# A change to a kernel

A Trainium2 kernel in raw Bass. Each change is traced through the code before it is run; then its result is given, and at the end why.

## The inputs

From the reference program:

~~~python
D_MODEL = 1024
BATCH = 1
SEQ = 256
DEPTH = 2
N_HEADS = 16
HEAD_DIM = D_MODEL // N_HEADS
N_MIXERS = 2
DILATED_GROUPS = ((128, 1), (512, 4), (2048, 16))
N_DIL_GROUPS = len(DILATED_GROUPS)
N_KV_HEADS = 4
Q_PER_KV = N_HEADS // N_KV_HEADS
Q_BLOCK = 128
GRID_W = 64
ROPE_THETA = 10000.0
D_FF = (7 * D_MODEL) // 2
N_EXPERTS = 8
TOP_K = 2
N_MOD = 6
EPS = 1e-6
NEG_INF = -1e30
kernel_name = 'hybrid_dilated_axial_moe_encoder'
_drawn_inputs = setup_inputs
def setup_inputs(seed: int = 0) -> dict:
    key = jax.random.key(seed)
    ks = jax.random.split(key, 18)
    f32 = jnp.float32
    D = D_MODEL
    def nrm(k, shape, fan_in):
        return jax.random.normal(k, shape, f32) * (fan_in ** -0.5)
    return {
        'x': jax.random.normal(ks[0], (BATCH, SEQ, D), f32),
        'c': jax.random.normal(ks[1], (BATCH, D), f32),
        'mod_w': nrm(ks[2], (DEPTH, D, N_MOD * D), D),
        'mod_b': 0.02 * jax.random.normal(ks[3], (DEPTH, N_MOD * D), f32),
        'norm_g': 1.0 + 0.02 * jax.random.normal(ks[4], (DEPTH, 4, D), f32),
        'l0_w_in': nrm(ks[5], (D, N_DIL_GROUPS * 3 * D), D),
        'l0_w_out': nrm(ks[6], (D, D), D),
        'l0_ffn_w_gate': nrm(ks[7], (D, D_FF), D),
        'l0_ffn_w_up': nrm(ks[8], (D, D_FF), D),
        'l0_ffn_w_down': nrm(ks[9], (D_FF, D), D_FF),
        'l1_w_in': nrm(ks[10], (D, D + 2 * N_KV_HEADS * HEAD_DIM), D),
        'l1_q_norm_g': 1.0 + 0.02 * jax.random.normal(ks[11], (HEAD_DIM,), f32),
        'l1_k_norm_g': 1.0 + 0.02 * jax.random.normal(ks[12], (HEAD_DIM,), f32),
        'l1_w_out': nrm(ks[13], (D, D), D),
        'l1_router_w': nrm(ks[14], (D, N_EXPERTS), D),
        'l1_exp_w_gate': nrm(ks[15], (N_EXPERTS, D, D_FF), D),
        'l1_exp_w_up': nrm(ks[16], (N_EXPERTS, D, D_FF), D),
        'l1_exp_w_down': nrm(ks[17], (N_EXPERTS, D_FF, D), D_FF),
    }
def setup_inputs(seed=0):
    import zlib
    import numpy as np
    out = dict(_drawn_inputs(seed))
    spreads = {}
    factors = {'l1_q_norm_g': 3.654, 'l1_k_norm_g': 3.653}
    for name, (base, spread) in spreads.items():
        noise = np.random.default_rng([zlib.crc32(name.encode()), seed]).standard_normal(out[name].shape)
        drawn = base * np.exp(spread * noise) if base else spread * noise
        out[name] = __import__('jax').numpy.asarray(drawn.astype(out[name].dtype))
    for name, factor in factors.items():
        out[name] = (out[name] * factor).astype(out[name].dtype)
    return out
~~~

## The kernel

This version passes the check below. Parts that the changes do not touch are left out, as marked.

~~~python
from contextlib import ExitStack
import numpy as np
import concourse.bass as bass
from concourse import mybir
F32 = mybir.dt.float32
F32R = mybir.dt.float32r
BF16 = mybir.dt.bfloat16
I32 = mybir.dt.int32
ALU = mybir.AluOpType
# ... lines 10 to 20 stand in the diff
NT = T // P
KC = D // P
NH = 16
DH = D // NH
NKV = 4
NG = 3
# ... lines 27 to 29 left out
NE = 8
NEXTRA = 3
NPASS = NE + NEXTRA
GRID_W = 64
EPS = 1e-6
BIG = 1e30
BANK = 512
# ... lines 37 to 45 left out
M_IN1 = M_FFN + 3 * NHALF
N_IN1 = 6
M_WO1 = M_IN1 + N_IN1
# ... lines 49 to 54 stand in the diff
    c = np.zeros((P, NCONST), np.float32)
    c[:, C_ID:C_ID + P] = np.eye(P)
    c[:, C_ONE:C_ONE + P] = 1.0
# ... lines 58 to 61 left out
    q = DH // 4
    freq = (np.float32(10000.0) ** (-np.arange(q, dtype=np.float32) / q)).astype(np.float32)
    for tt in range(NT):
        t = tt * P + np.arange(P)
        for n, pos in enumerate((t // GRID_W, t % GRID_W)):
            ang = pos.astype(np.float32)[:, None] * freq[None]
            at = C_COS + tt * DH + n * 2 * q
            c[:, at:at + q] = c[:, at + q:at + 2 * q] = np.cos(ang)
            at = C_SIN + tt * DH + n * 2 * q
            c[:, at:at + q] = -np.sin(ang)
            c[:, at + q:at + 2 * q] = np.sin(ang)
        dist = np.abs(t[:, None] - np.arange(T)[None]).astype(np.float32)
        for g, dil in enumerate(DILATIONS):
            seen = (dist % dil == 0) & (dist <= SIDE * dil)
            at = C_DIST + (tt * NG + g) * T
            c[:, at:at + T] = 16 * np.where(seen, dist, np.float32(BIG))
    return c
def slope(h):
    return float(np.exp2(np.float32(-8.0 * (h + 1) / NH)))
def build(nc, dram, out):
    ctx = ExitStack()
    with ctx:
        def sb(name, shape, dt=F32):
            return ctx.enter_context(nc.sbuf_tensor(name, shape, dt))
        def sem(name):
            return ctx.enter_context(nc.semaphore(name))
# ... lines 88 to 90 left out
        mraw = [sb(f"mraw{i}", [P, D]) for i in range(MRAW)]
        acc = sb("acc", [P, D])
        xs = sb("xs", [P, NT, D])
        xo = sb("xo", [P, NT, D])
# ... lines 95 to 97 left out
        gb = sb("gb", [P, D])
        cst = sb("cst", [P, NCONST])
# ... lines 100 to 108 left out
        gq = sb("gq", [P, 2, DH])
        zb = sb("zb", [P, BANK], BF16)
        arena = sb("arena", [P, 13056])
        rows = arena[:, 11776:12032].rearrange("p (a c) -> p a c", a=2)
        ht = arena[:, 0:KC * T].rearrange("p (k t) -> p k t", k=KC)
        dg = arena[:, 2048:3072]
        QT = arena[:, 0:3072].rearrange("p (g j t) -> p g j t", g=NG, j=4)
        KT = arena[:, 3072:6144].rearrange("p (g j t) -> p g j t", g=NG, j=4)
        V0 = arena[:, 6144:9216].rearrange("p (t g c) -> p t g c", t=NT, g=NG)
        SB = arena[:, 9216:11520].rearrange("p (b k) -> p b k", b=3)
# ... lines 119 to 132 stand in the diff
        hlo = sb("hlo", [P, BANK], F32R)
        yacc = arena[:, 4096:6144].rearrange("p (t c) -> p t c", t=NT)
        ye = arena[:, 6144:7168]
        xg = arena[:, 7168:8192].rearrange("p (k t) -> p k t", k=KC)
        Sel = arena[:, 8192:8448].rearrange("p (t s) -> p t s", t=NT)
        Sg = arena[:, 8448:8704].rearrange("p (t s) -> p t s", t=NT)
        SgT = arena[:, 8704:8960]
        rt = arena[:, 8960:9600]
# ... lines 141 to 148 left out
        R = {name: 16 * n for n, name in enumerate((
# ... lines 150 to 154 left out
        ident = cst[:, C_ID:C_ID + P]
        ones = cst[:, C_ONE:C_ONE + P]
        upper = cst[:, C_UP:C_UP + P]
        iota = cst[:, C_IOTA:C_IOTA + P]
# ... lines 159 to 164 stand in the diff
        hi_done = sem("hi_done")
        lo_done = sem("lo_done")
        w_used = sem("w_used")
        mod_landed = [sem(f"mod_landed{i}") for i in range(MRAW)]
        mod_used = sem("mod_used")
# ... lines 170 to 177 left out
        hroot = sem("hroot")
# ... lines 179 to 187 left out
        gb_done = sem("gb_done")
# ... lines 189 to 208 left out
        in1_evac = sem("in1_evac")
        rope = sem("rope")
# ... lines 211 to 217 left out
        sg_done = sem("sg_done")
        cur_done = sem("cur_done")
        selT = sem("selT")
        selT_e = sem("selT_e")
        gath = sem("gath")
        xg_done = sem("xg_done")
        ye_done = sem("ye_done")
        scat = sem("scat")
        y_add = sem("y_add")
# ... lines 227 to 234 left out
        def norm_of(k, post):
            at = ((k // 2) * 4 + (k % 2) * 2 + post) * KC
            return vcol[:, at:at + KC]
# ... lines 238 to 241 left out
        def _(sp):
            def fetch(s, rr, src, dims):
                waits(sp, lo_done, s - RAW + 1 + 6 * rr)
                k, n = dims
                sp.dma_start(raw[s % RAW][:, :].rearrange("p (k n) -> p k n", k=k), src).then_inc(landed[s % RAW], 16)
# ... lines 247 to 250 left out
            w_in = dram["l0_w_in"]
            def qkv_group(half, g, rr):
                for n in range(3):
# ... lines 254 to 259 stand in the diff
            with sp.Fori(0, NG) as g:
                qkv_group(1, g, g + NG)
            for k in range(4):
                fetch(M_WO0 + k, 0, rows_of(dram["l0_w_out"], 256 * k), (2, D))
            def gate_up(h, s, rr):
                fetch(s, rr, columns(dram["l0_ffn_w_gate"], h * 256), (KC, 256))
                fetch(s + 1, rr, columns(dram["l0_ffn_w_up"], h * 256), (KC, 256))
            def down(h, s, rr):
                fetch(s, rr, rows_of(dram["l0_ffn_w_down"], h * 256), (2, D))
            gate_up(0, M_FFN, 0)
            with sp.Fori(0, (NHALF - 2) // 2) as i:
# ... lines 271 to 276 left out
            for k in range(N_IN1):
                fetch(M_IN1 + k, 0, columns(dram["l1_w_in"], 256 * k), (KC, 256))
            for k in range(4):
                fetch(M_WO1 + k, 0, rows_of(dram["l1_w_out"], 256 * k), (2, D))
            def expert_half(name, e, k, c0):
                return dram[name][bass.ds(e, 1), 512 * k:512 * k + 512, bass.ds(c0, 512)].rearrange(
                    "a (k p) c -> p (a k) c", p=P)
            def e_gate_up(e, i, s, rr):
                for w, name in enumerate(("l1_exp_w_gate", "l1_exp_w_up")):
                    for k in range(2):
                        fetch(s + 2 * w + k, rr, expert_half(name, e, k, i * 512), (4, 512))
            def e_down(e, i, s, rr):
                for k in range(2):
                    fetch(s + k, rr, dram["l1_exp_w_down"][bass.ds(e, 1), bass.ds(i * 512 + 256 * k, 256), :]
                          .rearrange("a (k p) c -> p (a k) c", p=P), (2, D))
            def expert_pass(e, rr):
                e_gate_up(e, 0, M_MOE, rr)
                with sp.Fori(1, NF) as i:
# ... lines 295 to 298 left out
            sp.wait_ge(routed, 1)
            npass = sp.value_load(ids[0:1, NPASS + 1:NPASS + 2], min_val=NE, max_val=NPASS)
            with sp.Fori(1, npass) as p:
                e = sp.value_load(ids[0:1, bass.ds(p, 1)], min_val=0, max_val=NE - 1)
                expert_pass(e, NF * p)
            for k in range(SPL):
                fetch(M_MOE + k, NF * npass, expert_half("l1_exp_w_gate", 0, 0, 0), (4, 512))
            sp.wait_ge(x_new, 8)
            sp.dma_start(out.rearrange("b (t p) d -> p (b t) d", p=P), xs[:, :, :]).then_inc(stored, 16)
            sp.wait_ge(stored, 16)
        @block.gpsimd
        def _(pool):
            def fetch_vector(layer, v):
                for kc in range(KC):
                    waits(pool, mod_used, 48 * layer + 8 * v + kc - MRAW + 1)
                    src = dram["mod_w"][layer, kc * P:(kc + 1) * P, bass.ds(v * D, D)]
# ... lines 315 to 321 left out
        def _(act):
# ... lines 323 to 326 left out
            def squares(c, srcs):
                for tt in range(NT):
                    act.activation(xo[:, tt, :], srcs[tt], ACT.Square,
                                   accum_out=ss[:, c, tt:tt + 1]).then_inc(sq_done, 1)
                act.wait_ge(rs_done, 2 * c + 1)
                act.activation(rstd[:, c, :], rms[:, c, :], ACT.Sqrt).then_inc(sqrt_done, 1)
# ... lines 333 to 343 left out
                        act.wait_ge(ht_done, 4 * k + q + 1)
                        act.activation(ahi[:, 2 * q:2 * q + 2, :], ht[:, 2 * q:2 * q + 2, :],
                                       ACT.Copy).then_inc(ahi_done, 1)
# ... lines 347 to 361 stand in the diff
            squares(0, [xs[:, tt, :] for tt in range(NT)])
            for s in range(SPL):
                high(s)
            modulated(0)
            with act.Fori(0, 2) as half:
                for k in range(N_QKV_HALF):
# ... lines 368 to 370 left out
                    if n == 0:
                        ins = act.activation(QT[:, g, 2 * c:2 * c + 2, :], src, ACT.Copy, scale=float(DH) ** -0.5)
# ... lines 373 to 393 left out
            def mixer_out(at, m, sub, pairs):
# ... lines 395 to 432 left out
            act.wait_ge(w_used, M_IN1)
            squares(3, [ps[:, 2 * tt * BANK:2 * (tt + 1) * BANK] for tt in range(NT)])
            before_channel(1)
# ... lines 436 to 447 stand in the diff
                if q < 4:
                    ins = act.activation(QT1[:, 2 * q:2 * q + 2, :], src, ACT.Copy, scale=float(DH) ** -0.5)
                else:
# ... lines 451 to 471 left out
            npass = act.value_load(ids[0:1, NPASS + 1:NPASS + 2], min_val=NE, max_val=NPASS)
# ... lines 473 to 491 left out
            with act.Fori(0, npass) as p:
# ... lines 493 to 502 left out
                act.activation(ye, ps[:, 0:2 * BANK], ACT.Copy).then_inc(ye_done, 1)
            gate_row(3)
            act.wait_ge(y_add, 5 + 4 * npass)
            squares(7, [yacc[:, tt, :] for tt in range(NT)])
        @block.tensor
        def _(pe):
            def ready(s, rr=0):
                pe.wait_ge(lo_done, s + 1 + 6 * rr)
            def products(dst, stat, mov, start, stop):
                pe.matmul(dst, stat[0], mov[0], start=start, stop=False, skip_group_check=True)
                pe.matmul(dst, stat[0], mov[1], start=False, stop=False, skip_group_check=True)
                return pe.matmul(dst, stat[1], mov[0], start=False, stop=stop, skip_group_check=True)
# ... lines 515 to 532 left out
            def transpose_stream(k, src_ready):
                src_ready()
                for q in range(4):
                    if q >= 2:
                        pe.wait_ge(ht_done, 4 * k + q - 1)
                    for j in range(2):
                        for tt in range(NT):
                            kc = 2 * q + j
                            ins = pe.transpose(bank(4 + q % 2, (2 * j + tt) * P, (2 * j + tt + 1) * P),
                                               xo[:, tt, kc * P:(kc + 1) * P], ident)
                    ins.then_inc(xT_done, 1)
            def column_sums(V, b=7):
                pe.wait_ge(mod_used, 8 * V + 8)
                waits(pe, mcol_done, V)
# ... lines 547 to 549 left out
            def spread_gate(sub):
                pe.wait_ge(dg_done, sub + 1)
                for kc in range(KC):
# ... lines 553 to 559 stand in the diff
            column_sums(1)
            transpose_stream(0, lambda: (pe.wait_ge(xn_done, 2), pe.wait_ge(cols, 1)))
            pe.wait_ge(alo_done, 4)
            with pe.Fori(0, 2) as half:
# ... lines 564 to 572 left out
                for t in range(19):
                    if t < 16:
# ... lines 575 to 580 left out
                        for g in range(NG):
                            at = 2 * (u % 2) * BANK + g * T
                            ins = pe.matmul(ps[:, at:at + T], QT[r:r + 64, g, jp, tt * P:tt * P + P],
# ... lines 584 to 587 left out
                    if 2 <= t <= 17:
# ... lines 589 to 593 left out
                        for c in range(2 * NG):
                            ins = pe.transpose(ps[:, 4 * BANK + c * P:4 * BANK + c * P + P],
                                               SB[:, u % 3, c * P:c * P + P], ident)
# ... lines 597 to 600 left out
                    if t >= 3:
# ... lines 602 to 611 left out
                        for c in range(2 * NG):
                            ins = pe.matmul(ps[r:r + DH, (6 + jp % 2) * BANK + tt * P:(6 + jp % 2) * BANK + tt * P + P],
                                            V0[:, c % 2, c // 2, j * DH:j * DH + DH], PT[:, u % 2, c * P:c * P + P],
# ... lines 615 to 618 left out
            def mixer_out(k, m, sub):
                pe.wait_ge(alo_done, 4 * (k + 1))
                for j in range(4):
                    ready(m + j)
                    for tt in range(NT):
                        for n in range(2):
                            for kk in range(2):
                                kc = 2 * j + kk
                                ins = products(bank(2 * tt + n), act_T(kc, tt * P, tt * P + P),
                                               weights(m + j, kk * D + n * BANK, kk * D + n * BANK + BANK),
# ... lines 629 to 637 left out
            def hidden_T(f, dense):
                pe.wait_ge(h_ready, f + 1)
                for fc in range(4):
                    at = (fc % 2 * 256 + fc // 2 * P) if dense else fc * P
# ... lines 642 to 673 left out
            for k in range(N_IN1):
                if k >= 2:
                    pe.wait_ge(in1_evac, k - 1)
                tokens_by_columns(k % 2, M_IN1 + k)
            pe.wait_ge(rope, ROPE_END)
            for q in range(6):
                if q >= 2:
                    pe.wait_ge(q1_evac, q - 1)
                for j in range(2):
                    i = 2 * q + j
                    for tt in range(NT):
                        ins = pe.transpose(bank(4 + q % 2, (2 * j + tt) * P, (2 * j + tt + 1) * P),
                                           t1[:, tt, i * P:i * P + P], ident)
                ins.then_inc(pt_done, 1)
            for t in range(19):
# ... lines 689 to 698 left out
                if 2 <= t <= 17:
# ... lines 700 to 703 left out
                    for c in range(4):
                        ins = pe.transpose(bank(4 + u % 2, c * P, c * P + P), P1[:, u % 3, c * P:c * P + P], ident)
# ... lines 706 to 709 left out
                if t >= 3:
# ... lines 711 to 716 left out
                    for r in range(2):
                        for tk in range(NT):
                            at = D + NKV * DH + i // 2 * DH
                            ins = pe.matmul(ps[64 * r:64 * r + DH, (6 + i % 2) * BANK + tt * P:
                                               (6 + i % 2) * BANK + tt * P + P],
                                            qkv[:, tk, at:at + DH], PT1[:, u % 2, (2 * r + tk) * P:(2 * r + tk + 1) * P],
# ... lines 723 to 736 left out
            for at, first, second in ((0, ones, ones), (NE, upper, None), (2 * NE, ones, upper)):
                pe.matmul(bank(7, at, at + NE), first, mask[0], start=True, stop=second is None)
                if second is not None:
                    ins = pe.matmul(bank(7, at, at + NE), second, mask[1], start=False, stop=True)
            ins.then_inc(counted, 1)
            pe.wait_ge(routed, 1)
            npass = pe.value_load(ids[0:1, NPASS + 1:NPASS + 2], min_val=NE, max_val=NPASS)
# ... lines 744 to 750 left out
            def expert_tiles(b, s, rr):
                for k in range(2):
                    ready(s + k, rr)
                    for kk in range(4):
                        kc = 4 * k + kk
# ... lines 756 to 767 stand in the diff
                rr = NF * p
# ... lines 769 to 785 stand in the diff
                    expert_tiles(4, M_MOE + 4, rr + i - 1)
                    hidden_T(f + i - 1, False)
                    expert_tiles(5, M_MOE + 6, rr + i - 1)
# ... lines 789 to 798 stand in the diff
                dve.wait_ge(hi_done, s + 1 + 6 * rr)
                waits(dve, w_used, s - SPL + 1 + 6 * rr)
                dve.tensor_tensor(wlo[s % SPL][:, :], raw[s % RAW][:, :], whi[s % SPL][:, :].bitcast(F32),
                                  ALU.subtract).then_inc(lo_done, 1)
            def mod_tile(V, kc):
                dve.wait_ge(mod_landed[kc % MRAW], 16 * (2 * V + kc // MRAW + 1))
                src, c = mraw[kc % MRAW][:, :], ccol[:, kc:kc + 1]
                if kc == 0:
                    waits(dve, colsum, V)
                    dve.tensor_scalar(acc[:, :], src, c, None, ALU.mult).then_inc(mod_used, 1)
                else:
                    dve.wait_ge(mod_used, 8 * V + kc)
                    dve.scalar_tensor_tensor(acc[:, :], src, c, acc[:, :], ALU.mult, ALU.add).then_inc(mod_used, 1)
            def mod_store(V, b=7):
                dve.wait_ge(colsum, V + 1)
                dve.tensor_tensor(mcol[:, bass.ds(V, 1), :].rearrange("p a k -> p (a k)"), bank(b, 0, KC),
                                  bcol[:, bass.ds(V * KC, KC)], ALU.add).then_inc(mcol_done, 1)
            def root(c):
                dve.wait_ge(sq_done, 2 * (c + 1))
                dve.tensor_scalar(rms[:, c, :], ss[:, c, :], 1.0 / D, EPS, ALU.mult, ALU.add).then_inc(rs_done, 1)
                dve.wait_ge(sqrt_done, c + 1)
                dve.reciprocal(rstd[:, c, :], rstd[:, c, :]).then_inc(rs_done, 1)
                dve.wait_ge(rs_done, 2 * c + 2)
            def modulation(k):
                dve.wait_ge(mcol_done, k // 2 * 6 + k % 2 * 3 + 2)
                dve.scalar_tensor_tensor(acol[:, k, :], scale_of(k), 1.0, norm_of(k, 0), ALU.add,
                                         ALU.mult).then_inc(acol_done, 1)
            def normalise(c, n):
                root(c)
                for tt in range(NT):
                    dve.tensor_scalar(xo[:, tt, :], xs[:, tt, :], rstd[:, c, tt:tt + 1], None,
                                      ALU.mult).then_inc(xn_done, 1)
# ... lines 831 to 835 left out
            def diagonals(sub):
                dve.wait_ge(mcol_done, sub // 2 * 6 + sub % 2 * 3 + 3)
                dve.tensor_tensor(gcol[:, sub, :], gate_of(sub), norm_of(sub, 1), ALU.mult).then_inc(gcol_done, 1)
                dve.wait_ge(gcol_done, sub + 1)
                for kc in range(KC):
                    ins = dve.tensor_scalar(dg[:, kc * P:(kc + 1) * P], ident, gcol[:, sub, kc:kc + 1], None, ALU.mult)
                ins.then_inc(dg_done, 1)
            def residual(c, sub, ys):
                root(c)
                dve.wait_ge(gb_done, sub + 1)
                for tt in range(NT):
                    dve.scalar_tensor_tensor(xo[:, tt, :], ys[tt], rstd[:, c, tt:tt + 1], gb[:, :], ALU.mult,
                                             ALU.mult).then_inc(post_t, 1)
                for tt in range(NT):
                    dve.wait_ge(post_t, 2 * sub + tt + 1)
                    dve.tensor_tensor(xs[:, tt, :], xs[:, tt, :], xo[:, tt, :], ALU.add).then_inc(x_new, 1)
# ... lines 852 to 855 left out
            dve.tensor_copy(bcol[:, :], bank(4, 128, 224)).then_inc(cols, 1)
            dve.wait_ge(cols, 1)
            dve.wait_ge(c_act, 1)
# ... lines 859 to 867 stand in the diff
            with dve.Fori(0, 2) as half:
                for k in range(N_QKV_HALF):
                    low(k + SPL, 3 * half)
# ... lines 871 to 876 left out
                dve.tensor_scalar(cst[:, C_DIST:NCONST], cst[:, C_DIST:NCONST], 1.0 / 16, None,
                                  ALU.mult).then_inc(dist_ok, 1)
                dve.wait_ge(dist_ok, half + 1)
                for t in range(19):
                    if t < 16:
# ... lines 882 to 885 left out
                        at = C_DIST + tt * NG * T
                        dve.scalar_tensor_tensor(SB[:, u % 3, :], cst[:, at:at + NG * T], -slope(j),
                                                 ps[:, 2 * (u % 2) * BANK:2 * (u % 2) * BANK + NG * T],
                                                 ALU.mult, ALU.add).then_inc(sb_done, 1)
                        dve.wait_ge(sb_done, 16 * half + u + 1)
                        dve.tensor_reduce(nm[:, u:u + 1], SB[:, u % 3, :], AX, ALU.max, negate=True).then_inc(nm_done, 1)
                    if t == 1:
                        mod_store(4 * half + 3)
                    if 1 <= t <= 16:
                        u = t - 1
                        dve.wait_ge(e_done, 16 * half + u + 1)
                        dve.reciprocal(rden[:, u:u + 1], den[:, u:u + 1]).then_inc(rd_done, 1)
                        dve.wait_ge(rd_done, 16 * half + u + 1)
                        dve.tensor_scalar(SB[:, u % 3, :], SB[:, u % 3, :], rden[:, u:u + 1], None,
                                          ALU.mult).then_inc(pn_done, 1)
# ... lines 901 to 923 left out
            normalise(2, 1)
            low_stationary(2)
            diagonals(1)
            def hidden(f, used):
                dve.wait_ge(silu_done, f + 1)
                dve.wait_ge(w_used, used)
                dve.tensor_tensor(hsb, sgl, bank(5), ALU.mult).then_inc(h_ready, 1)
# ... lines 931 to 951 left out
            normalise(4, 2)
            low_stationary(3)
            step = [0]
            def chain(ins):
                step[0] += 1
                ins.then_inc(rope, 1)
                dve.wait_ge(rope, step[0])
            for tt in range(NT):
                for n in range(2):
                    g = gq[:, n, :].rearrange("p (b c d) -> p b c d", b=2, c=2)
                    sn = cst[:, C_SIN + tt * DH:C_SIN + tt * DH + DH].rearrange("p (b c d) -> p b c d", b=2, c=2)
                    so = sg_[:, tt, n, :].rearrange("p (b c d) -> p b c d", b=2, c=2)
                    dve.tensor_tensor(cg[:, tt, n, :], gq[:, n, :], cst[:, C_COS + tt * DH:C_COS + tt * DH + DH], ALU.mult)
                    for c in range(2):
# ... lines 966 to 1001 stand in the diff
                    u = t
                    dve.wait_ge(s_done, 32 + u + 1)
                    src = ps[:, 2 * (u % 2) * BANK:2 * (u % 2) * BANK + 2 * BANK].rearrange("p (r c) -> p r c", r=2)
                    dve.tensor_reduce(nm[:, 2 * u:2 * u + 2], src[:, :, 0:T], AX, ALU.max, negate=True).then_inc(nm_done, 1)
                if 1 <= t <= 16:
                    u = t - 1
                    dve.wait_ge(e_done, 32 + u + 1)
                    dve.reciprocal(rden[:, 2 * u:2 * u + 2], den[:, 2 * u:2 * u + 2]).then_inc(rd_done, 1)
                    dve.wait_ge(rd_done, 32 + u + 1)
                    for r in range(2):
                        pr = P1[:, u % 3, r * T:r * T + T]
                        ins = dve.tensor_scalar(pr, pr, rden[:, 2 * u + r:2 * u + r + 1], None, ALU.mult)
# ... lines 1014 to 1028 left out
            normalise(6, 3)
            dve.memset(yacc, 0.0).then_inc(y_add, 1)
            dve.memset(ye, 0.0).then_inc(ye_done, 1)
            dve.memset(SgT, 0.0).then_inc(selT_e, 1)
# ... lines 1033 to 1040 left out
            def per_tile(at):
                return rt[:, at:at + 2]
            def spread(v):
                return v.unsqueeze(2).broadcast_to([P, NT, NE])
            def over_tiles(v):
                return v.unsqueeze(1).broadcast_to([P, NT, NE])
            desc = cst[:, C_DESC:C_DESC + NE]
            dve.wait_ge(logits, 1)
            routing(dve.tensor_copy(rt[:, R["L"]:R["L"] + 16], bank(6, 0, 16)))
            for src, mx, fx, oh in (("L", R_M1, R_F, "oh1"), ("l2", R_M2, R_F2, "oh2")):
                routing(dve.tensor_reduce(per_tile(mx), r3(src), AX, ALU.max))
                routing(dve.tensor_tensor(r3("eq"), r3(src), spread(per_tile(mx)), ALU.is_equal))
                routing(dve.tensor_tensor(r3("cand"), r3("eq"), over_tiles(desc), ALU.mult))
                routing(dve.tensor_reduce(per_tile(fx), r3("cand"), AX, ALU.max))
                routing(dve.tensor_tensor(r3(oh), over_tiles(desc), spread(per_tile(fx)), ALU.is_equal))
                if oh == "oh1":
                    routing(dve.scalar_tensor_tensor(rt[:, R["l2"]:R["l2"] + 16], rt[:, R["oh1"]:R["oh1"] + 16], -BIG,
                                                     rt[:, R["L"]:R["L"] + 16], ALU.mult, ALU.add))
            routing(dve.tensor_tensor(r3("mask"), r3("oh1"), r3("oh2"), ALU.add))
# ... lines 1060 to 1062 left out
            routing(dve.tensor_scalar(per_tile(R_G2), per_tile(R_E), 1.0, None, ALU.add))
            routing(dve.reciprocal(per_tile(R_G1), per_tile(R_G2)))
            routing(dve.tensor_tensor(per_tile(R_G2), per_tile(R_E), per_tile(R_G1), ALU.mult))
            routing(dve.tensor_tensor(r3("gate"), r3("oh1"), spread(per_tile(R_G1)), ALU.mult))
            routing(dve.tensor_tensor(r3("gt2"), r3("oh2"), spread(per_tile(R_G2)), ALU.mult))
            routing(dve.tensor_tensor(r3("gate"), r3("gate"), r3("gt2"), ALU.add))
            assert made[0] == R_MASK
            dve.wait_ge(counted, 1)
            routing(dve.scalar_tensor_tensor(rt[:, R["rank"]:R["rank"] + 16], bank(7, NE, 3 * NE), 1.0,
                                             rt[:, R["mask"]:R["mask"] + 16], ALU.add, ALU.mult))
            routing(dve.tensor_scalar(rt[:, R["rank"]:R["rank"] + 16], rt[:, R["rank"]:R["rank"] + 16], -1.0, None, ALU.add))
# ... lines 1074 to 1077 left out
            for d in (1, 2, 4):
                routing(dve.tensor_copy(b, a))
                routing(dve.tensor_tensor(b[:, d:NE], a[:, d:NE], a[:, 0:NE - d], ALU.add))
                a, b = b, (other if b is cum else cum)
            total = a[:, NE - 1:NE]
            routing(dve.tensor_scalar(idf[:, NPASS + 1:NPASS + 2], total, float(NE), None, ALU.add))
# ... lines 1084 to 1087 left out
            routing(dve.tensor_copy(idf[:, 0:NE], cst[:, C_EI:C_EI + NE]))
            for name, at in (("rank", 0), ("gate", 2)):
                routing(dve.tensor_copy(tab[:, 0:NE, at:at + 2].rearrange("p e t -> p t e"), r3(name)))
            sel = rt[:, R["eq"]:R["eq"] + NE]
            for x in range(NEXTRA):
                routing(dve.scalar_tensor_tensor(sel, before, float(x), ovf, ALU.is_equal, ALU.mult))
                routing(dve.tensor_tensor(rt[:, R["cand"]:R["cand"] + NE], sel, cst[:, C_EI:C_EI + NE], ALU.mult))
                routing(dve.tensor_reduce(idf[:, NE + x:NE + x + 1], rt[:, R["cand"]:R["cand"] + NE], AX, ALU.add))
                for name, at in (("rank", 0), ("gate", 2)):
                    routing(dve.tensor_tensor(r3("tmp"), r3(name), over_tiles(sel), ALU.mult))
                    if at:
                        routing(dve.tensor_reduce(tab[:, NE + x, at:at + 2], r3("tmp"), AX, ALU.add))
                    else:
                        routing(dve.tensor_reduce(per_tile(R_F), r3("tmp"), AX, ALU.add))
                        routing(dve.tensor_scalar(tab[:, NE + x, 0:2], per_tile(R_F), -float(P), None, ALU.add))
            dve.tensor_copy(ids[0:1, 0:NPASS + 2], idf[0:1, 0:NPASS + 2]).then_inc(routed, 1)
            dve.wait_ge(routed, 1)
            npass = dve.value_load(ids[0:1, NPASS + 1:NPASS + 2], min_val=NE, max_val=NPASS)
# ... lines 1106 to 1108 left out
                ins.then_inc(sel_done, 1)
            def add_scattered(p):
                dve.wait_ge(y_add, 1 + 4 * p)
# ... lines 1112 to 1118 stand in the diff
            slots(tab[:, 0, :])
            gathered_low(0)
            with dve.Fori(0, npass) as p:
# ... lines 1122 to 1125 left out
                for tt in range(NT):
                    ins = dve.tensor_scalar(Sg[:, tt, :], iota, cur[:, tt:tt + 1], cur[:, 2 + tt:3 + tt],
                                            ALU.is_equal, ALU.mult)
                ins.then_inc(sg_done, 1)
                slots(cur[:, 4:8])
                for k in range(3):
# ... lines 1132 to 1140 stand in the diff
                    low(s + 1 + SPL, q)
                    hidden_low(f + i - 1)
                    low(s + 2 + SPL, q)
                    hidden(f + i, s + 4 + 6 * q)
# ... lines 1145 to 1151 stand in the diff
            residual(7, 3, [yacc[:, tt, :] for tt in range(NT)])
_INS = ["x", "c", "mod_w", "mod_b", "norm_g", "l0_w_in", "l0_w_out", "l0_ffn_w_gate", "l0_ffn_w_up", "l0_ffn_w_down",
        "l1_w_in", "l1_q_norm_g", "l1_k_norm_g", "l1_w_out", "l1_router_w", "l1_exp_w_gate", "l1_exp_w_up",
        "l1_exp_w_down"]
def kernel(**inputs):
# ... lines 1157 to 1160 left out
    arrays["consts"] = constants()
    dram = {name: nc.dram_tensor(name, a.shape, mybir.dt.from_np(a.dtype), kind="ExternalInput").ap()
            for name, a in arrays.items()}
    out = nc.dram_tensor("out", (1, T, D), F32, kind="ExternalOutput").ap()
    build(nc, dram, out)
    r = run_bass_kernel_spmd(nc, [arrays], core_ids=[0])
    return r.results[0]["out"]
~~~

## The check

Each version is built for the chip and then run in the instruction-level simulator with its race detector on. The run must end, and the outputs must be finite and agree with the reference within bounds. A version can fail by a data race, a semaphore race, a deadlock, NaN or inf, wrong values, a read of memory that it has not written, or a refusal by the build. The simulator fills memory that was never written with NaN and refuses most reads of bytes that still belong to an earlier tile. The race detector takes semaphore waits and drains, with what follows from them, as order. Queue order serves between TensorE's matmuls and transposes, except in the row-tile case below; on another engine it does not order a compute instruction's write after an earlier compute instruction's read, whatever the distance. It also counts as data races, when nothing orders them, two engines on one PSUM bank and 32-partition quadrant, reads included; two matmuls from different row tiles of one tiling mode into one bank and quadrant; and two Pool instructions in which different Q7 cores both read or both write the same 16 partitions, the cores being counted from each operand's start partition. A wait on an engine's compute instruction covers its earlier compute instructions. Most reads of SBUF or PSUM bytes last written under another tensor's name are refused, padding included.

## Change 1, to the kernel above

~~~diff
--- before.py
+++ after.py
@@ -10,11 +10,12 @@
 ACT = mybir.ActivationFunctionType
 AX = mybir.AxisListType.X
 DGE_RING = 3072
-SETUP = 8 * 16
+VECTORS = 4 * 16
+SETUP = 5 * 16
 R_DIFF = 14
 R_MASK = 20
-ROPE_TILE = 11
-ROPE_END = 1 + 2 * ROPE_TILE
+ROPE_TILE = 7
+ROPE_END = 1 + 5 * ROPE_TILE
 P = 128
 D = 1024
 T = 256
@@ -49,6 +50,7 @@
 M_MOE = M_WO1 + 4
 NF = FF // 512
 N_PASS = 6 * NF
+SCATTER_BANKS = (2, 3, 7, 5)
 C_ID, C_ONE, C_UP, C_IOTA, C_DESC, C_EI, C_COS, C_SIN, C_DIST = 0, 128, 256, 384, 512, 520, 528, 656, 784
 NCONST = C_DIST + NT * NG * T
 def constants():
@@ -119,14 +121,14 @@
         PT = arena[:, 11520:13056].rearrange("p (b k) -> p b k", b=2)
         qkv = arena[:, 0:3072].rearrange("p (t c) -> p t c", t=NT)
         t1 = arena[:, 3072:6144].rearrange("p (t c) -> p t c", t=NT)
-        t2 = arena[:, 9216:10496]
+        t2 = arena[:, 9216:10240].rearrange("p (n t h d) -> p n t h d", n=2, t=NT, d=DH)
         QT1 = arena[:, 6144:8192].rearrange("p (j t) -> p j t", j=KC)
         KT1 = arena[:, 8192:9216].rearrange("p (j t) -> p j t", j=NKV)
         P1 = arena[:, 9216:10752].rearrange("p (b k) -> p b k", b=3)
         PT1 = arena[:, 10752:11776].rearrange("p (b k) -> p b k", b=2)
         cg = arena[:, 12288:12544].rearrange("p (t n d) -> p t n d", t=NT, n=2)
         sg_ = arena[:, 12544:12800].rearrange("p (t n d) -> p t n d", t=NT, n=2)
-        hs1 = arena[:, 12800:12920].rearrange("p (n t h) -> p n t h", n=3, t=NT)
+        hs1 = arena[:, 12800:12920].rearrange("p (n k t h) -> p n k t h", n=3, k=5, t=NT)
         sgl = arena[:, 3072:3584]
         hsb = arena[:, 3584:4096]
         hhi = sb("hhi", [P, BANK], F32R)
@@ -159,6 +161,7 @@
         ps = ctx.enter_context(nc.psum_tensor("ps", [P, 8 * BANK], F32))
         def bank(b, a=0, z=BANK):
             return ps[:, b * BANK + a:b * BANK + z]
+        vectors = sem("vectors")
         setup = sem("setup")
         zeroed = sem("zeroed")
         landed = [sem(f"landed{i}") for i in range(RAW)]
@@ -254,6 +257,7 @@
                     for c in range(2):
                         fetch(M_QKV + n * 2 + c, rr, columns(w_in, half * 512 + g * 3 * D + n * D + c * 256),
                               (KC, 256))
+            sp.wait_ge(mod_used, 8)
             qkv_group(0, 0, 0)
             with sp.Fori(1, NG) as g:
                 qkv_group(0, g, g)
@@ -347,15 +351,16 @@
             def gate_row(k):
                 act.wait_ge(gbp_done, k + 1)
                 act.activation(gb[:, :], ps[:, 4 * BANK:6 * BANK], ACT.Copy).then_inc(gb_done, 1)
-            act.dma_start(cst[:, :], dram["consts"]).then_inc(setup, 16)
-            act.dma_start(rows[0:64, 0, :], dram["norm_g"].rearrange("l n (k p) -> (l n k) p", p=P)).then_inc(setup, 16)
-            act.dma_start(rows[64:72, 0, :], dram["c"].rearrange("b (k p) -> (b k) p", p=P)).then_inc(setup, 16)
-            act.dma_start(rows[0:96, 1, :], dram["mod_b"].rearrange("l (k p) -> (l k) p", p=P)).then_inc(setup, 16)
+            act.dma_start(rows[0:64, 0, :], dram["norm_g"].rearrange("l n (k p) -> (l n k) p", p=P)).then_inc(vectors, 16)
+            act.dma_start(rows[64:72, 0, :], dram["c"].rearrange("b (k p) -> (b k) p", p=P)).then_inc(vectors, 16)
+            act.dma_start(rows[0:96, 1, :], dram["mod_b"].rearrange("l (k p) -> (l k) p", p=P)).then_inc(vectors, 16)
+            act.dma_start(cst[:, 0:C_DIST], dram["consts"][:, 0:C_DIST]).then_inc(vectors, 16)
             act.dma_start(xs[:, :, :], dram["x"].rearrange("b (t p) d -> p (b t) d", p=P)).then_inc(setup, 16)
             for n, name in enumerate(("l1_q_norm_g", "l1_k_norm_g")):
                 act.dma_start(gq[:, n, :], dram[name].rearrange("(a d) -> a d", a=1).broadcast_to([P, DH]))\
                    .then_inc(setup, 16)
             act.dma_start(rw[:, :, :], dram["l1_router_w"].rearrange("(k p) e -> p k e", p=P)).then_inc(setup, 16)
+            act.dma_start(cst[:, C_DIST:NCONST], dram["consts"][:, C_DIST:NCONST]).then_inc(setup, 16)
             act.wait_ge(cols, 1)
             act.activation(ccol[:, :], vcol[:, 64:72], ACT.Silu).then_inc(c_act, 1)
             act.wait_ge(setup, SETUP)
@@ -436,12 +441,16 @@
             modulated(2)
             for k in range(N_IN1):
                 act.wait_ge(w_used, M_IN1 + k + 1)
+                if k < 5:
+                    if k:
+                        act.wait_ge(rope, 2 + (k - 1) * ROPE_TILE)
+                    act.activation(t2[:, 0].rearrange("p t h d -> p (t h d)"), bank(k % 2), ACT.Square)
                 act.activation(qkv[:, :, k * 256:k * 256 + 256], bank(k % 2).rearrange("p (t c) -> p t c", t=NT),
                                ACT.Copy).then_inc(in1_evac, 1)
                 high(M_IN1 + k + SPL)
-            for tt in range(NT):
-                act.wait_ge(rope, 4 + tt * ROPE_TILE)
-                act.activation(hs1[:, 0, tt, :], hs1[:, 1, tt, :], ACT.Sqrt).then_inc(hroot, 1)
+                if k < 5:
+                    act.wait_ge(rope, 3 + k * ROPE_TILE)
+                    act.activation(hs1[:, 0, k], hs1[:, 1, k], ACT.Sqrt).then_inc(hroot, 1)
             for q in range(6):
                 act.wait_ge(pt_done, 32 + q + 1)
                 src = bank(4 + q % 2)
@@ -553,7 +562,7 @@
                     ins = pe.matmul(ps[:, 4 * BANK + kc * P:4 * BANK + (kc + 1) * P], ones, dg[:, kc * P:(kc + 1) * P],
                                     start=True, stop=True)
                 ins.then_inc(gbp_done, 1)
-            pe.wait_ge(setup, SETUP)
+            pe.wait_ge(vectors, VECTORS)
             pe.transpose(bank(4, 0, 72), rows[0:72, 0, :], ident[0:72, 0:72])
             pe.transpose(bank(4, 128, 224), rows[0:96, 1, :], ident[0:96, 0:96]).then_inc(turned, 1)
             column_sums(0)
@@ -756,12 +765,11 @@
                         ins = products(bank(b), act_T(kc, 0, P), weights(s + k, kk * BANK, kk * BANK + BANK),
                                        kc == 0, kc == KC - 1)
                     ins.then_inc(w_used, 1)
-            scatter_banks = (2, 3, 7, 6)
             def scatter(p):
                 pe.wait_ge(ye_done, p + 1)
                 pe.wait_ge(selT_e, p + 1)
                 for n in range(4):
-                    pe.matmul(bank(scatter_banks[n]), SgT[:, n // 2 * P:n // 2 * P + P],
+                    pe.matmul(bank(SCATTER_BANKS[n]), SgT[:, n // 2 * P:n // 2 * P + P],
                               ye[:, n % 2 * BANK:n % 2 * BANK + BANK], start=True, stop=True).then_inc(scat, 1)
             gather(0)
             with pe.Fori(0, npass) as p:
@@ -769,17 +777,13 @@
                 f = NHALF + NF * p
                 pe.wait_ge(alo_done, 20 + p + 1)
                 pe.wait_ge(silu_done, f)
+                pe.wait_ge(selT_e, p + 1)
                 expert_tiles(4, M_MOE, rr)
                 pe.wait_ge(h_ready, f)
+                pe.wait_ge(y_add, 4 * p + 1)
                 expert_tiles(5, M_MOE + 2, rr)
-                scatter(p)
-                pe.wait_ge(y_add, 4 * p + 3)
                 gather(p + 1)
-                pe.wait_ge(sg_done, p + 1)
-                pe.wait_ge(y_add, 4 * p + 5)
-                for tt in range(NT):
-                    ins = pe.transpose(bank(7, tt * P, tt * P + P), Sg[:, tt, :], ident)
-                ins.then_inc(selT, 1)
+                pe.wait_ge(ye_done, p + 1)
                 open_banks(2)
                 with pe.Fori(1, NF) as i:
                     pe.wait_ge(silu_done, f + i)
@@ -789,10 +793,18 @@
                     down_tile(f + i - 1, M_MOE + 8, rr + i - 1, 0, False)
                     down_tile(f + i - 1, M_MOE + 9, rr + i - 1, 2, False)
                 hidden_T(f + NF - 1, False)
+                scatter(p)
+                pe.wait_ge(sg_done, p + 1)
+                for tt in range(NT):
+                    ins = pe.transpose(bank(4, tt * P, tt * P + P), Sg[:, tt, :], ident)
+                ins.then_inc(selT, 1)
                 down_tile(f + NF - 1, M_MOE + N_PASS - 2, rr, 0, False)
                 down_tile(f + NF - 1, M_MOE + N_PASS - 1, rr, 2, False, last=True)
+            pe.wait_ge(y_add, 4 * npass + 1)
+            pe.wait_ge(selT_e, npass + 1)
+            spread_gate(3)
+            pe.wait_ge(gb_done, 4)
             scatter(npass)
-            spread_gate(3)
         @block.vector
         def _(dve):
             def low(s, rr=0):
@@ -859,9 +871,10 @@
             for V in range(2):
                 for kc in range(KC):
                     mod_tile(V, kc)
+                if V == 0:
+                    normalise(0, 0)
                 mod_store(V)
             modulation(0)
-            normalise(0, 0)
             for s in range(SPL):
                 low(s)
             low_stationary(0)
@@ -966,36 +979,33 @@
                         ins = dve.tensor_tensor(so[:, :, c, :], g[:, :, 1 - c, :], sn[:, :, c, :], ALU.mult)
             chain(ins)
             for k in range(N_IN1):
+                if k < 5:
+                    qk = qkv[:, :, k * 256:k * 256 + 256].rearrange("p t (h d) -> p t h d", d=DH)
+                    n, q4 = k // 4, DH // 4
+                    dve.wait_ge(in1_evac, k + 1)
+                    chain(dve.tensor_reduce(hs1[:, 2, k], t2[:, 0], AX, ALU.add))
+                    chain(dve.tensor_scalar(hs1[:, 1, k], hs1[:, 2, k], 1.0 / DH, EPS, ALU.mult, ALU.add))
                 low(M_IN1 + k + SPL)
-            dve.wait_ge(in1_evac, 5)
-            NQK = NH + NKV
-            for tt in range(NT):
-                qk = qkv[:, tt, 0:NQK * DH]
-                qk3 = qk.rearrange("p (h d) -> p h d", d=DH)
-                t23 = t2.rearrange("p (h d) -> p h d", d=DH)
-                q_out = t1[:, tt, 0:D].rearrange("p (h d) -> p h d", d=DH)
-                k_out = t1[:, tt, D:D + 2 * NKV * DH].rearrange("p (h c d) -> p h c d", h=NKV, c=2)
-                chain(dve.tensor_tensor(t2, qk, qk, ALU.mult))
-                chain(dve.tensor_reduce(hs1[:, 0, tt, :], t23, AX, ALU.add))
-                chain(dve.tensor_scalar(hs1[:, 1, tt, :], hs1[:, 0, tt, :], 1.0 / DH, EPS, ALU.mult, ALU.add))
-                dve.wait_ge(hroot, tt + 1)
-                chain(dve.reciprocal(hs1[:, 2, tt, :], hs1[:, 0, tt, :]))
-                chain(dve.tensor_tensor(qk3, qk3, hs1[:, 2, tt, :].unsqueeze(2).broadcast_to([P, NQK, DH]), ALU.mult))
-                for n, (a, z) in enumerate(((0, NH), (NH, NQK))):
+                if k < 5:
+                    dve.wait_ge(hroot, k + 1)
+                    chain(dve.reciprocal(hs1[:, 2, k], hs1[:, 0, k]))
+                    chain(dve.tensor_tensor(qk, qk, hs1[:, 2, k].unsqueeze(3).broadcast_to([P, NT, 4, DH]), ALU.mult))
                     for b in range(2):
                         for c in range(2):
-                            at, q4 = (2 * b + c) * DH // 4, DH // 4
-                            frm = (2 * b + 1 - c) * q4
+                            at, frm = (2 * b + c) * q4, (2 * b + 1 - c) * q4
                             ins = dve.tensor_tensor(
-                                t23[:, a:z, at:at + q4], qk3[:, a:z, frm:frm + q4],
-                                sg_[:, tt, n, at:at + q4].unsqueeze(1).broadcast_to([P, z - a, q4]), ALU.mult)
+                                t2[:, 1, :, :, at:at + q4], qk[:, :, :, frm:frm + q4],
+                                sg_[:, :, n, at:at + q4].unsqueeze(2).broadcast_to([P, NT, 4, q4]), ALU.mult)
                     chain(ins)
-                    cos = cg[:, tt, n, :].unsqueeze(1).broadcast_to([P, z - a, DH])
-                    chain(dve.tensor_tensor(q_out if n == 0 else qk3[:, a:z, :], qk3[:, a:z, :], cos, ALU.mult))
-                chain(dve.tensor_tensor(q_out, q_out, t23[:, 0:NH, :], ALU.add))
-                for c in range(2):
-                    ins = dve.tensor_tensor(k_out[:, :, c, :], qk3[:, NH:NQK, :], t23[:, NH:NQK, :], ALU.add)
-                chain(ins)
+                    chain(dve.tensor_tensor(qk, qk, cg[:, :, n, :].unsqueeze(2).broadcast_to([P, NT, 4, DH]), ALU.mult))
+                    if n == 0:
+                        dst = t1[:, :, k * 256:k * 256 + 256].rearrange("p t (h d) -> p t h d", d=DH)
+                        chain(dve.tensor_tensor(dst, qk, t2[:, 1], ALU.add))
+                    else:
+                        dst = t1[:, :, D:D + 2 * NKV * DH].rearrange("p t (h c d) -> p t h c d", h=NKV, c=2)
+                        for c in range(2):
+                            ins = dve.tensor_tensor(dst[:, :, :, c, :], qk, t2[:, 1], ALU.add)
+                        chain(ins)
             assert step[0] == ROPE_END, step
             for t in range(19):
                 if t < 16:
@@ -1112,7 +1122,7 @@
                 for n in range(4):
                     dve.wait_ge(scat, 4 * p + n + 1)
                     part = yacc[:, n // 2, n % 2 * BANK:n % 2 * BANK + BANK]
-                    dve.tensor_tensor(part, part, bank((2, 3, 7, 6)[n]), ALU.add).then_inc(y_add, 1)
+                    dve.tensor_tensor(part, part, bank(SCATTER_BANKS[n]), ALU.add).then_inc(y_add, 1)
             def gathered_low(p):
                 dve.wait_ge(ahi_done, 20 + p + 1)
                 dve.tensor_tensor(alo[:, :, 0:P], xg, ahi[:, :, 0:P].bitcast(F32), ALU.subtract).then_inc(alo_done, 1)
@@ -1132,9 +1142,6 @@
                     low(M_MOE + k + SPL, rr)
                 hidden(f, M_MOE + 4 + 6 * rr)
                 low(M_MOE + 3 + SPL, rr)
-                add_scattered(p)
-                dve.wait_ge(selT, p + 1)
-                dve.tensor_copy(SgT, bank(7, 0, NT * P)).then_inc(selT_e, 1)
                 with dve.Fori(1, NF) as i:
                     s, q = M_MOE + 4, rr + i - 1
                     low(s + SPL, q)
@@ -1145,7 +1152,10 @@
                     for k in range(3, 6):
                         low(s + k + SPL, q)
                 hidden_low(f + NF - 1)
+                dve.wait_ge(selT, p + 1)
+                dve.tensor_copy(SgT, bank(4, 0, NT * P)).then_inc(selT_e, 1)
                 gathered_low(p + 1)
+                add_scattered(p)
                 for k in range(2):
                     low(M_MOE + N_PASS - 2 + k + SPL, rr)
             add_scattered(npass)
~~~

### Trace

1. The diff in order.
- SETUP is split into VECTORS = 64 and SETUP = 80. ROPE_TILE becomes 7 and ROPE_END becomes 36.
- SCATTER_BANKS is (2, 3, 7, 5) instead of (2, 3, 7, 6).
- `t2` and `hs1` get new views.
- A semaphore `vectors` is added, and SP waits `mod_used` 8.
- The ACT setup DMAs are reordered, and `cst` is loaded in two parts.
- The ACT layer-1 loop gains Square and Sqrt. The first PE wait becomes `vectors`.
- In the PE pass loop, scatter and the Sg transposes (now bank 4) move behind the last `hidden_T`. The tail order changes.
- DVE `normalise(0, 0)` moves, rope runs per k, and the SgT copy and `add_scattered(p)` move.

2. Setup counts. `vectors` gets three `rows` DMAs and `cst[:, 0:C_DIST]`, which is 4*16 = 64. `setup` gets xs, two gq, rw and the distance part, which is 5*16 = 80. Both waits are for the full total, so the Trainium skill's DMA rule that only the full increment proves landing is met. PE reads `rows` and `ident` (columns 0:128) after 64. `upper`, `iota` and the cos and sin columns end at 784 = C_DIST, so they are in the first part.

3. Does anything read xs or the distances before 80? DVE `normalise(0, 0)` enters `root(0)`, which waits `sq_done` 2. ACT raises it after `act.wait_ge(setup, SETUP)`. The distance scaling comes later on DVE. Both reads are ordered.

4. Can the moved normalise lock? DVE finishes eight V=0 tiles (`mod_used` 8), then waits for ACT squares. ACT needs `cols`, which DVE raised earlier, and the DMAs. DVE then reaches `mod_store(0)`, which waits `colsum` 1, and PE gives that after `mod_used` 8. SP waits the same 8, and ACT `high(s)` stands behind squares, so the weights arrive. ACT's Square scratch in `xo` is finished before DVE writes `xo`, by `sq_done`. No cycle forms.

5. Shapes. `t2` is 2*2*4*64 = 1024 = 10240-9216. `hs1` is 3*5*2*4 = 120, as sliced. `bank(k % 2)` holds (t, 256), and 256 is 4 heads of 64, so the Square output order fits `p (t h d)`. The operands have at most three free dimensions: `qk` has steps 1536, 64, 1, and `dst[:, :, :, c, :]` has t, h, d. The skill's `s3s3d3_tt` layout names three 3-D patterns, and its SBUF page separates partitions (`num_active_channels`) from element steps. Nothing exceeds that form. All SBUF inputs start in quadrant 0.

6. Rope counts. The initial chain makes 1. For each k: reduce 2+7k, scale 3+7k, reciprocal 4+7k, multiply 5+7k, rotate 6+7k, cosine 7+7k, add 8+7k. At k=4 the add makes 36 = ROPE_END. ACT's `3 + k * ROPE_TILE` is the scale. For k=1 the wait of 2 is the k=0 reduce, and for k=4 it is 23, the k=3 reduce. So Square never overwrites `t2[:, 0]` before its reader.

7. Is Square visible to DVE? It has no increment, but the following Copy raises `in1_evac`, and a wait on that compute instruction covers that engine's earlier compute instructions. The bank is also released only by that Copy. DVE's use of `t2[:, 1]` is chained to its own add. The key branch writes t1 columns 1024:1536, which the six pairs of PE transposes read after 36.

8. Is there a lock between ACT and DVE at k? ACT issues `high(M_IN1+k+SPL)` before waiting for the scale. DVE computes the scale before `low`, then waits `hroot` k+1. ACT reaches Sqrt without needing `low` of this k. At k=5 both skip rope. Later P1 writes over `t2` follow PE's wait for `rope` 36 through the score products.

9. MoE pass p=0. `selT_e` is 1 and `y_add` is 1 from the memsets, so the new PE waits pass. `expert_tiles(5)` and `gather(1)` need `y_add` 1. After `hidden_T(f+NF-1)`, `scatter(0)` multiplies the zeroed SgT and ye into 2, 3, 7, 5. The transposes fill bank 4 and raise `selT` to 1. DVE copies SgT (`selT_e` 2), does `gathered_low(1)`, and adds four times (`y_add` 5).

10. Pass p=1. The waits are `selT_e` 2 before bank 4 is rewritten and `y_add` 5 before bank 5 and gather. The `scat` waits in DVE are 4p+n+1 = 5 to 8, matching four matmuls per pass. Scatter(1) uses ye of pass 0 (`ye_done` 2) and SgT of pass 0, a correct pair.

11. Are banks 4 and 5 free at the end of a pass? `hidden_T` waits `h_ready` f+NF. That DVE multiply reads bank 5 and follows `silu_done`, so the ACT use of bank 4 is finished too. The SgT overwrite follows `selT`, which follows scatter on PE. Sg is rewritten only after DVE waited `selT`.

12. Banks 0 and 1: the added `pe.wait_ge(ye_done, p + 1)` replaces the wait that left with scatter. A new ye needs the final down products, which PE issues behind scatter; the exact ACT wait line is left out.

13. Does scatter(p) overwrite banks 2 and 3 before ACT has evacuated `gather(p + 1)`? The old `y_add` 4p+3 before gather points to banks 2 and 3 as the gather target. PE waits no `xg_done` in the printed lines. If the ACT evacuation precedes a silu of the inner loop, the `h_ready` wait covers it. If it stands at the end of the pass, the new scatter races. The ACT lines 473 to 502 are left out, so this stays open. DVE's own adds follow `ahi_done` through `gathered_low`.

14. Is there a cycle at the end of a pass? DVE waits `selT` after `hidden_low`. PE reaches selT needing only `ye_done` p+1, `selT_e` p+1 and `sg_done` p+1, all earlier. The final down weights had their lows earlier, SPL steps ahead. DVE then frees PE for the next pass.

15. Tail. PE waits `y_add` 4*npass+1 and `selT_e` npass+1, both raised in the last pass. `spread_gate(3)` fills banks 4 and 5, and ACT reads them after its ye copy. PE waits `gb_done` 4 before `scatter(npass)` touches bank 5. ACT waits `y_add` only after `gate_row(3)`. The final count is 5+4*npass.

16. Weighing. Every printed count and release agrees. The riskiest new access is scatter(p) on bank 5, closed by `h_ready` f+NF before it and `pe.wait_ge(y_add, 4 * p + 1)` after it. The one unproved order is the evacuation of banks 2 and 3, whose lines are left out. If a fault exists, a data race there is the likeliest. The forecast is a pass.

Verdict before the run: it passes the check (chance of passing: 70 in 100).

### Result

The version passed the check.

## Why change 1 passed

A near version failed with a data race:

~~~text
PsumBankConflict: PSUM bank conflict (core 0): PE WRITE(ps) and the earlier DVE READ(ps) both use PSUM bank 2, partitions 0-31, and nothing orders them: the earlier instruction is DVE instruction #1283 and engine PE is only synchronized with DVE instructions through #1281.
Prior Instruction I-6199 : DVE TensorTensor wait:S[scat]>=R[DVE_tmp_6195] out=[dt.float32@arena_set+4096:[[13056, 128], [1, 512]]] in=[dt.float32@arena_set+4096:[[13056, 128], [1, 512]], dt.float32@ps_set+1024:[[4096, 128], [1, 512]]] op=AluOpType.add  update:S[y_add]++1
[cut]
~~~

From that version to this one (the hunks that bear on the fault; 11 others are left out):

~~~diff
--- before.py
+++ after.py
@@ -793,6 +801,9 @@
                 down_tile(f + NF - 1, M_MOE + N_PASS - 2, rr, 0, False)
                 down_tile(f + NF - 1, M_MOE + N_PASS - 1, rr, 2, False, last=True)
+            pe.wait_ge(y_add, 4 * npass + 1)
+            pe.wait_ge(selT_e, npass + 1)
+            spread_gate(3)
+            pe.wait_ge(gb_done, 4)
             scatter(npass)
-            spread_gate(3)
         @block.vector
         def _(dve):
~~~

The place that could most easily have broken is the tail. In the last pass `gathered_low(p + 1)` is followed by `add_scattered(p)`, which reads banks 2, 3, 7 and 5 through `bank(SCATTER_BANKS[n])`. PE's `scatter(npass)` then overwrites those banks. Its own waits, `ye_done` and `selT_e`, do not cover these adds, because DVE raises `selT_e` before them. `pe.wait_ge(y_add, 4 * npass + 1)` does: 1 from the memset plus four adds per pass. It stands before both `spread_gate(3)` and the scatter.

The near version had no such wait after the loop. Its message names a DVE add of bank 2 (`ps_set+1024`) into `arena_set+4096`, the n = 0 add, as DVE #1283, with PE synchronized only through #1281. It does not name the PE instruction; `scatter(npass)` is the likely one: the only hunk shown as bearing on the fault is at the tail, and in the loop of the passing version `pe.wait_ge(y_add, 4 * p + 1)` precedes the gather.

The new order also puts `spread_gate(3)` first. `pe.wait_ge(gb_done, 4)` holds the bank 5 scatter until ACT has read the gate. In the near order the gate matmuls, which write banks 4 and 5, followed the scatter with no printed `y_add` wait. If the near version already scattered into bank 5, which its printed lines do not show, that is likely a second conflict, not run.

The deciding rule, two engines on one bank and quadrant need an order, comes from the check, the message and the PSUM skill page.

On a chip. No chip run of this version is shown, and a pass in the simulator leaves that open.

The trace in hindsight. Step 15 decided it by quoting the tail waits, but it did not say that `y_add` 4*npass+1 protects banks 2, 3, 7 and 5 from the last in-loop adds; step 16 ranked the in-loop bank 5 use as riskiest instead.

Step 16 is false in "The one unproved order": there are two, since step 12 also leaves open "the exact ACT wait line" for ye. Step 7 is inexact in "the six pairs of PE transposes": each of the six `q` rounds has four transposes, and only the last two rounds (i = 8 to 11) read t1 columns 1024:1536. Its order, after `rope` 36, holds.

The counts recomputed hold: 64 and 80, ROPE_END 36, `scat` 5 to 8, `y_add` 5 after pass 0.

Steps 12 and 13 rest on left-out ACT lines. The pass settles both doubts for the simulator's detector: it reported no race on banks 0 and 1 or on banks 2 and 3. The possible race of step 13 was not reported in this version.

To carry over. When reads of PSUM banks move to the end of a loop body, check the first write to those banks after the loop as well as the one in the next trip, and find the wait that covers the last trip's final read.
